# A change to a kernel

A Trainium2 kernel in Tile for eight cores. Each change is traced through the code before it is run; then its result is given, and at the end why.

## The inputs

From the reference program:

~~~python
D_MODEL = 1024
BATCH = 1
SEQ = 2048
DEPTH = 2
N_META = 16
BLOCK = 128
META_PAD = BLOCK - N_META
HEAD_DIM = 64
ROPE_THETA = 10000.0
NORM_EPS = 1e-6
NEG_INF = -1e30
SWA_HEADS = D_MODEL // (2 * HEAD_DIM)
SWA_KV_HEADS = SWA_HEADS // 4
SWA_GROUP = SWA_HEADS // SWA_KV_HEADS
SWA_WINDOW = 128
SWA_WIDTH = SWA_HEADS * HEAD_DIM
SWA_KV_WIDTH = SWA_KV_HEADS * HEAD_DIM
CONV_CHANNELS = D_MODEL // 2
CONV_WIDTH = 31
CONV_LN_EPS = 1e-5
SB_HEADS = D_MODEL // HEAD_DIM
SB_WIDTH = SB_HEADS * HEAD_DIM
AB_SPLITS = (SWA_WIDTH, SWA_KV_WIDTH, SWA_KV_WIDTH, SWA_WIDTH, 2 * CONV_CHANNELS, CONV_CHANNELS)
AB_IN = sum(AB_SPLITS)
AB_MIX = SWA_WIDTH + CONV_CHANNELS
SB_SPLITS = (SB_WIDTH, SB_WIDTH, SB_WIDTH, SB_WIDTH)
SB_IN = sum(SB_SPLITS)
N_EVEN = (DEPTH + 1) // 2
N_ODD = DEPTH // 2
kernel_name = "hybrid_swa_conformer_stickbreaking_trunk"
_drawn_inputs = setup_float32
def setup_float32(seed: int = 0) -> dict:
    key = jax.random.key(0)
    ks = jax.random.split(key, 16)
    f32 = jnp.float32
    nrm = lambda k, s: jax.random.normal(k, s, dtype=f32)
    return {
        "x": nrm(ks[0], (BATCH, SEQ, D_MODEL)),
        "meta_tokens": nrm(ks[1], (N_META, D_MODEL)),
        "ab_pre_norm": 1.0 + 0.05 * nrm(ks[2], (N_EVEN, D_MODEL)),
        "ab_w_in": nrm(ks[3], (N_EVEN, D_MODEL, AB_IN)) * D_MODEL ** -0.5,
        "ab_sinks": nrm(ks[4], (N_EVEN, SWA_HEADS)),
        "ab_conv_w": nrm(ks[5], (N_EVEN, CONV_WIDTH, CONV_CHANNELS)) * CONV_WIDTH ** -0.5,
        "ab_conv_b": 0.02 * nrm(ks[6], (N_EVEN, CONV_CHANNELS)),
        "ab_conv_ln_g": 1.0 + 0.05 * nrm(ks[7], (N_EVEN, CONV_CHANNELS)),
        "ab_conv_ln_b": 0.02 * nrm(ks[8], (N_EVEN, CONV_CHANNELS)),
        "ab_w_pw2": nrm(ks[9], (N_EVEN, CONV_CHANNELS, CONV_CHANNELS)) * CONV_CHANNELS ** -0.5,
        "ab_w_out": nrm(ks[10], (N_EVEN, AB_MIX, D_MODEL)) * AB_MIX ** -0.5,
        "ab_post_norm": 1.0 + 0.05 * nrm(ks[11], (N_EVEN, D_MODEL)),
        "sb_pre_norm": 1.0 + 0.05 * nrm(ks[12], (N_ODD, D_MODEL)),
        "sb_w_in": nrm(ks[13], (N_ODD, D_MODEL, SB_IN)) * D_MODEL ** -0.5,
        "sb_w_out": nrm(ks[14], (N_ODD, SB_WIDTH, D_MODEL)) * SB_WIDTH ** -0.5,
        "sb_post_norm": 1.0 + 0.05 * nrm(ks[15], (N_ODD, D_MODEL)),
    }
def setup_float32(seed=0):
    import zlib
    import numpy as np
    out = dict(_drawn_inputs(seed))
    spreads = {}
    factors = {'ab_sinks': 8.0, 'ab_conv_ln_b': 3.337}
    for name, (base, spread) in spreads.items():
        noise = np.random.default_rng([zlib.crc32(name.encode()), seed]).standard_normal(out[name].shape)
        drawn = base * np.exp(spread * noise) if base else spread * noise
        out[name] = __import__('jax').numpy.asarray(drawn.astype(out[name].dtype))
    for name, factor in factors.items():
        out[name] = (out[name] * factor).astype(out[name].dtype)
    return out
def setup_inputs():
    return {k: jnp.asarray(v).astype(jnp.bfloat16) for k, v in setup_float32(0).items()}
~~~

## The kernel

This version passes the check below. Parts that the changes do not touch are left out, as marked.

~~~python
from contextlib import ExitStack
import numpy as np
import ml_dtypes
import concourse.bass as bass
import concourse.tile as tile
from concourse import mybir
from concourse.kernels.custom_comms.mesh import tile_mesh_allgather_device
from concourse.libnrt import PhysicalAddress
from concourse.replica_groups import get_dma_mask_from_physical, logical_to_physical_core_id
F32 = mybir.dt.float32
BF = mybir.dt.bfloat16
I32 = mybir.dt.int32
ACT = mybir.ActivationFunctionType
ALU = mybir.AluOpType
AX = mybir.AxisListType
GROUPS = [list(range(8))]
NEG = -1e30
LEFT = 2.0 ** -36
def input_shard_spec():
    return {}
def _consts():
    bf = ml_dtypes.bfloat16
# ... lines 23 to 25 left out
    for r in range(8):
        pos = np.concatenate([16 + 256 * r - 128 + np.arange(384), np.arange(16)]).astype(np.float64)
        ang = inv[:, None] * pos[None, :]
        rope[r, :, 0] = np.tile(np.cos(ang), (4, 1))
        rope[r, :, 1] = np.tile(np.sin(ang), (4, 1))
# ... lines 31 to 64 left out
def _peer(arm, rank):
    phys = logical_to_physical_core_id(arm.logical - arm.logical % 8 + rank)
    return PhysicalAddress.from_phys(phys), get_dma_mask_from_physical(arm.pa.phys, phys)
def _engines_from(arm, rank):
    phys = logical_to_physical_core_id(arm.logical - arm.logical % 8 + rank)
    return bin(get_dma_mask_from_physical(phys, arm.pa.phys)).count("1")
def kernel(tc, ins, outs):
    nc = tc.nc
    out = outs[0]
    C = _consts()
# ... lines 75 to 77 left out
    POOL, SP = mybir.EngineType.Pool, mybir.EngineType.SP
    gath_in = nc.dram_tensor("gath_in", [2, 128, 1024], BF)
    gath = nc.dram_tensor("gath", [9, 2, 128, 1024], BF)
    cwdram = nc.dram_tensor("cwdram", [4, 8, 512], BF)
    ubd = [nc.dram_tensor("ubd%d" % j, [256, 336], BF) for j in range(2)]
    import contextlib
    with contextlib.ExitStack() as st:
        cpool = st.enter_context(tc.sbuf_pool(name="const", bufs=1))
        keep = st.enter_context(tc.sbuf_pool(name="keep", bufs=1))
        psA = st.enter_context(tc.psum_pool(name="psA", bufs=2))
        psB = st.enter_context(tc.psum_pool(name="psB", bufs=1))
        psT = st.enter_context(tc.psum_pool(name="psT", bufs=1))
        l0 = contextlib.ExitStack()
        xp = l0.enter_context(tc.sbuf_pool(name="xp", bufs=1))
        xin = xp.tile([128, 3, 1024], BF, name="xin")
        xm = xp.tile([16, 1024], BF, name="xm")
# ... lines 94 to 97 left out
        packa = cpool.tile([128, 304], BF, name="packa")
        nc.scalar.dma_start(out=packa[:], in_=cd["packa"][:, :])
        ident, rotT, cmask, mm = packa[:, 0:128], packa[:, 128:256], packa[:, 256:288], packa[0:16, 288:304]
        vecs = cpool.tile([28, 128], BF, name="vecs")
# ... lines 102 to 105 left out
        sink = cpool.tile([128, 8], BF, name="sink")
# ... lines 107 to 111 left out
        wq = win.tile([128, 8, 768], BF, name="wq")
        wglu = win.tile([128, 8, 1024], BF, name="wglu")
        wga = win.tile([128, 8, 512], BF, name="wga")
        wgb = win.tile([128, 8, 512], BF, name="wgb")
        packb = cpool.tile([128, 1474], BF, name="packb")
# ... lines 117 to 122 left out
        cwr = cpool.tile([128, 4, 32], BF, name="cwr")
        nc.sync.dma_start(out=wga[:], in_=w_in_d[:, :, 768:1280])
        nc.sync.dma_start(out=wgb[:], in_=w_in_d[:, :, 2304:2816])
        wpw = w0.tile([128, 4, 512], BF, name="wpw")
        wo0 = w0.tile([128, 8, 1024], BF, name="wo0")
        gpost = cpool.tile([128, 2, 1024], BF, name="gpost")
        w1d = ins["sb_w_in"][0].rearrange("(c p) n -> p c n", p=128)
        mhalf = cpool.tile([128, 4], F32, name="mhalf")
        nc.gpsimd.memset(mhalf[:], -0.5)
        onesb = cpool.tile([128, 128], BF, name="onesb")
        nc.vector.memset(onesb[:], 1.0)
        onesf = cpool.tile([128, 128], F32, name="onesf")
        identf = cpool.tile([128, 128], F32, name="identf")
        flag = cpool.tile([128, 2], F32, name="flag")
        kT1 = keep.tile([128, 3, 8, 128], BF, name="kT1")
        v1 = keep.tile([128, 3, 1024], BF, name="v1")
        mtu = keep.tile([128, 8, 16], BF, name="mtu")
        mt = keep.tile([128, 8, 128], BF, name="mt")
        vec = cpool.tile([128, 28], F32, name="vec")
        GAB, CB, LG, LB, GSB = 0, 8, 12, 16, 20
        def rstd_of(dst, ss, n, p=128):
            t = keep.tile([128, 4], F32, name="rs_tmp", tag="rs_tmp", bufs=4)
            nc.vector.tensor_scalar(t[:p, :n], ss, 1.0 / 1024, 1e-6, ALU.mult, ALU.add)
            nc.gpsimd.tensor_tensor(dst, t[:p, :n], mhalf[:p, :n], ALU.pow)
        a0 = l0.enter_context(tc.sbuf_pool(name="a0", bufs=1))
        hnT = a0.tile([128, 8, 400], BF, name="hnT")
        sq = a0.tile([128, 1024], BF, name="sq")
        ss0 = a0.tile([128, 4], F32, name="ss0")
        rs0 = a0.tile([128, 4], F32, name="rs0")
        nc.vector.memset(ss0[:], 1.0)
        def proj(ps, w, col, t0, t1, rhs=hnT):
            for c in range(8):
                nc.tensor.matmul(ps, w(c, col), rhs[:, c, t0:t1], start=(c == 0), stop=(c == 7))
        def w_lin(t):
            return lambda c, col: t[:, c, col:col + 128]
        qT = a0.tile([128, 4, 272], BF, name="qT")
        kT = a0.tile([128, 2, 400], BF, name="kT")
        def rope_out(dst, ps, t0, t1, n):
            qb = a0.tile([128, 400], BF, name="qb", tag="qb", bufs=2)
            nc.scalar.copy(qb[:, :n], ps)
            ps2 = psB.tile([128, 512], F32, name="ps2", tag="b")
            nc.tensor.matmul(ps2[:, :n], rotT, qb[:, :n], start=True, stop=True)
            t1_ = a0.tile([128, 400], BF, name="r1", tag="r1", bufs=2)
            t2_ = a0.tile([128, 400], BF, name="r2", tag="r2", bufs=2)
            nc.vector.tensor_tensor(t1_[:, :n], qb[:, :n], rope[:, 0, t0:t1], ALU.mult)
            nc.vector.tensor_tensor(t2_[:, :n], ps2[:, :n], rope[:, 1, t0:t1], ALU.mult)
            nc.vector.tensor_tensor(dst, t1_[:, :n], t2_[:, :n], ALU.add)
        ub = a0.tile([128, 4, 336], BF, name="ub")
        nc.vector.memset(ub[:, :, 286:316], 0.0)
        nc.vector.memset(ub[:, :, 332:336], 0.0)
        xs4 = a0.tile([128, 16, 330], BF, name="xs4")
        def f_q(i):
            ps = psA.tile([128, 512], F32, name="psq", tag="a")
            proj(ps[:, :272], w_lin(wq), 128 * i, 128, 400)
            rope_out(qT[:, i, :], ps[:, :272], 128, 400, 272)
        v0 = a0.tile([128, 4, 128], BF, name="v0")
        wkd = a0.tile([128, 8, 2, 2, 64], BF, name="wkd")
        xt = [(xin[:, 1, :], 128, 128), (xin[:, 2, :], 128, 256), (xm[:], 16, 384), (xin[:, 0, :], 128, 0)]
        ET = mybir.EngineType
        with tc.manual_schedule(engines={ET.PE, ET.DVE, ET.Pool, ET.Activation, ET.SP}):
            vps = psT.tile([128, 152], BF, name="vps", tag="t")
# ... lines 184 to 188 left out
            def x_out(i, tp):
                t, p, c0 = xt[i]
                nc.vector.tensor_tensor(hnT[:, 0:5, c0:c0 + p], tp[:, 0:5, :p], vec[:, GAB:GAB + 5].unsqueeze(2).to_broadcast([128, 5, p]), ALU.mult)
                for c in range(5, 8):
                    nc.scalar.activation(hnT[:, c, c0:c0 + p], tp[:, c, :p], ACT.Copy, scale=vec[:, GAB + c:GAB + c + 1])
            prev = None
            for i, (t, p, c0) in enumerate(xt):
                xn = a0.tile([128, 1024], BF, name="xn", tag="xn", bufs=2)
                nc.vector.tensor_scalar(xn[:p, :], t, rs0[:p, i:i + 1], None, ALU.mult)
                tp = psA.tile([128, 8, 128], BF, name="tp", tag="a")
# ... lines 199 to 203 left out
            x_out(3, prev)
            nc.gpsimd.tensor_copy(wkd[:, :, :, 0, :], wq[:, :, 512:640].rearrange("p c (k d) -> p c k d", k=2))
            nc.vector.tensor_copy(wkd[:, :, :, 1, :], wq[:, :, 512:640].rearrange("p c (k d) -> p c k d", k=2))
            f_q(0)
            for k in range(2):
                ps = psA.tile([128, 512], F32, name="psk", tag="a")
                proj(ps[:, :400], lambda c, kk: wkd[:, c, kk].rearrange("p a d -> p (a d)"), k, 0, 400)
                rope_out(kT[:, k, :], ps[:, :400], 0, 400, 400)
            ps = psA.tile([128, 512], F32, name="psv", tag="a")
            for t in range(4):
                p = 128 if t < 3 else 16
                for c in range(8):
                    nc.tensor.matmul(ps[:p, 128 * t:128 * t + 128], hnT[:, c, 128 * t:128 * t + p], wq[:, c, 640:768], start=(c == 0), stop=(c == 7))
            nc.scalar.copy(v0[:, 0:3, :], ps[:, 0:384].rearrange("p (t d) -> p t d", t=3))
            nc.scalar.copy(v0[:16, 3, :], ps[:16, 384:512])
            for o, (k, n) in list(zip(vo, vl))[1:]:
                nc.scalar.dma_start(out=vecs[o:o + n, :], in_=ins[k][0, :].rearrange("(c p) -> c p", p=128))
# ... lines 221 to 226 left out
            for j, k in enumerate(("ab_post_norm", "sb_post_norm")):
                nc.sync.dma_start(out=gpost[:, j, :], in_=ins[k][0, :].partition_broadcast(128))
            nc.gpsimd.memset(onesf[:], 1.0)
            nc.gpsimd.memset(kT1[:, 0], 0.0)
            nc.gpsimd.memset(v1[:, 0], 0.0)
            nc.gpsimd.memset(mt[:], 0.0)
            nc.gpsimd.tensor_copy(identf[:], ident)
            nc.gpsimd.tensor_copy(flag[:], packb[:, 1344:1346])
        def f_vec():
            vps = psT.tile([128, 152], BF, name="vps", tag="t")
            nc.tensor.transpose(vps[:, 0:28], vecs[:], ident[0:28, 0:28])
            nc.vector.tensor_copy(vec[:, 8:28], vps[:, 8:28])
        def f_glu(i):
            psb = psA.tile([128, 512], F32, name="psgb", tag="a")
            proj(psb[:, :302], w_lin(wglu), 512 + 128 * i, 98, 400)
            tb = a0.tile([128, 302], BF, name="tb", tag="tb", bufs=2)
            nc.scalar.activation(tb[:], psb[:, :302], ACT.Tanh, scale=0.5)
            psa = psA.tile([128, 512], F32, name="psga", tag="a")
# ... lines 245 to 255 left out
        ga = a0.tile([128, 4, 272], BF, name="ga")
        gb = a0.tile([128, 4, 272], BF, name="gb")
        def f_gate(w, g, i):
            ps = psA.tile([128, 512], F32, name="psg", tag="a")
            proj(ps[:, :272], w_lin(w), 128 * i, 128, 400)
            tg = a0.tile([128, 272], BF, name="tg", tag="tg", bufs=2)
            nc.scalar.activation(tg[:], ps[:, :272], ACT.Tanh, scale=0.5)
            nc.vector.scalar_tensor_tensor(g[:, i, :], tg[:], 1.0, ps[:, :272], ALU.add, ALU.mult)
        mixT = a0.tile([128, 8, 272], BF, name="mixT")
        nsink = cpool.tile([128, 8], F32, name="nsink")
        nc.vector.tensor_scalar(nsink[:], sink[:], -1.0, None, ALU.mult)
        state = {}
        def at_a(i, qb):
# ... lines 269 to 272 left out
            sc = psB.tile([128, 2, 512], F32, name="sc", tag="b2", bufs=2)
            for h in range(2):
                r = slice(64 * h, 64 * h + 64)
                nc.tensor.matmul(sc[:np_, h, 0:16], qT[r, i, q0:q0 + np_], kT[r, kv, 384:400], start=True, stop=(qb < 2), skip_group_check=True)
                if qb < 2:
                    nc.tensor.matmul(sc[:, h, 16:272], qT[r, i, q0:q0 + 128], kT[r, kv, q0:q0 + 256], start=True, stop=False, skip_group_check=True)
            for h in range(2):
                if qb < 2:
                    nc.tensor.matmul(sc[:, h, 16:272], ident, m0[:, qb, 16:272], start=False, stop=True, skip_group_check=True)
                else:
                    nc.tensor.matmul(sc[:16, h, 0:16], ident[0:16, 0:16], mm, start=False, stop=True, skip_group_check=True)
            nm = a0.tile([128, 2], F32, name="nm", tag="nm", bufs=3)
            nc.vector.tensor_reduce(nm[:np_], sc[:np_, :, 0:nk], AX.X, ALU.max, negate=True)
            m_ = a0.tile([128, 2], F32, name="m_", tag="m_", bufs=3)
            ns = nsink[:np_, 2 * i:2 * i + 2]
            nc.vector.scalar_tensor_tensor(m_[:np_], nm[:np_], 0.125, ns, ALU.mult, ALU.min)
            p_ = a0.tile([128, 2, 272], BF, name="p_", tag="p_", bufs=3)
            rsum = a0.tile([128, 4], F32, name="rsum", tag="rsum", bufs=3)
            dsk = a0.tile([128, 2], F32, name="dsk", tag="dsk", bufs=3)
# ... lines 292 to 296 left out
            rd = a0.tile([128, 2], F32, name="rd", tag="rd", bufs=3)
# ... lines 298 to 301 left out
        def at_b(i, qb):
            p_ = state[i, qb]
            np_ = 128 if qb < 2 else 16
            tp = psT.tile([128, 2, 3, 128], BF, name="tpp", tag="t")
            pT = a0.tile([128, 2, 3, 128], BF, name="pT", tag="pT", bufs=2)
            for h in range(2):
                nc.tensor.transpose(tp[:16, h, 0, :np_], p_[:np_, h, 0:16], ident[:np_, :np_])
                if qb < 2:
                    nc.tensor.transpose(tp[:, h, 1, :], p_[:, h, 16:144], ident)
                    nc.tensor.transpose(tp[:, h, 2, :], p_[:, h, 144:272], ident)
            nc.scalar.copy(pT[:16, :, 0, :np_], tp[:16, :, 0, :np_])
            if qb < 2:
                nc.vector.tensor_copy(pT[:, :, 1:3, :], tp[:, :, 1:3, :])
            state[i, qb] = pT
        def at_c(i, qb):
            pT = state.pop((i, qb))
            vr = slice(64 * (i // 2), 64 * (i // 2) + 64)
            np_ = 128 if qb < 2 else 16
            q0 = 128 * qb
            o = psB.tile([128, 512], F32, name="o0", tag="b")
            for h in range(2):
                r = slice(64 * h, 64 * h + 64)
                nc.tensor.matmul(o[r, 0:np_], v0[0:16, 3, vr], pT[:16, h, 0, :np_], start=True, stop=(qb == 2))
                if qb < 2:
                    nc.tensor.matmul(o[r, 0:128], v0[:, qb, vr], pT[:, h, 1, :], start=False, stop=False)
                    nc.tensor.matmul(o[r, 0:128], v0[:, qb + 1, vr], pT[:, h, 2, :], start=False, stop=True)
            nc.vector.scalar_tensor_tensor(mixT[:, i, q0:q0 + np_], o[:, 0:np_], 0.5, ga[:, i, q0:q0 + np_], ALU.mult, ALU.mult)
        yb = a0.tile([128, 4, 272], BF, name="yb")
        cws = a0.tile([128, 8, 16], F32, name="cws")
        cwd = a0.tile([128, 16, 8, 32], BF, name="cwd")
        def f_cw():
            tpw = psT.tile([128, 128], BF, name="tpw", tag="t")
            nc.tensor.transpose(tpw[:], cwr[:].rearrange("p s c -> p (s c)"), ident)
            nc.scalar.copy(cws[:].rearrange("p q g -> p (q g)"), tpw[:])
            nc.gpsimd.memset(cws[96:128, 7, :], 0.0)
        def f_cwd(i):
            nc.gpsimd.tensor_tensor(
                cwd[:, 4 * i:4 * i + 4],
                cmask.unsqueeze(1).unsqueeze(1).to_broadcast([128, 4, 8, 32]),
                cws[:].rearrange("p q g -> p g q")[:, 4 * i:4 * i + 4].unsqueeze(3).to_broadcast([128, 4, 8, 32]), ALU.mult)
        def f_conv(i):
            ps = psA.tile([128, 512], F32, name="psc", tag="a")
            for q in range(8):
                for g in range(4):
                    nc.tensor.matmul(ps[32 * g:32 * g + 32, :302], cwd[:, 4 * i + g, q, :], xs4[:, 4 * i + g, 4 * q:4 * q + 302], start=(q == 0), stop=(q == 7), skip_group_check=True, tile_position=(0, 32 * g))
            nc.scalar.activation(yb[:, i, 0:256], ps[:, 0:256], ACT.Identity, bias=vec[:, CB + i:CB + i + 1])
            nc.scalar.activation(yb[:, i, 256:272], ps[:, 286:302], ACT.Identity, bias=vec[:, CB + i:CB + i + 1])
        mean = a0.tile([128, 272], BF, name="mean")
        xc = a0.tile([128, 4, 272], BF, name="xc")
        sqc = a0.tile([128, 4, 272], BF, name="sqc")
        c2 = a0.tile([128, 4, 272], BF, name="c2")
        def f_ln1():
            mps = psA.tile([128, 512], F32, name="mps", tag="a")
            for i in range(4):
                nc.tensor.matmul(mps[:, :272], onesb[:], yb[:, i, :], start=(i == 0), stop=(i == 3))
            nc.scalar.activation(mean[:], mps[:, :272], ACT.Copy, scale=1.0 / 512)
            nc.vector.tensor_tensor(xc[:], yb[:], mean[:].unsqueeze(1).to_broadcast([128, 4, 272]), ALU.subtract)
            nc.vector.tensor_tensor(sqc[:], xc[:], xc[:], ALU.mult)
        def f_ln2():
            vps2 = psB.tile([128, 512], F32, name="vps2", tag="b")
# ... lines 362 to 365 left out
            var = a0.tile([128, 4], F32, name="var")
            nc.gpsimd.memset(var[:], 1.0)
            nc.vector.tensor_scalar(var[:, 0:2], vps2[:, 0:2], 1.0 / 512, 1e-5, ALU.mult, ALU.add)
            nc.vector.tensor_scalar(var[:16, 2:3], vps2[:16, 2:3], 1.0 / 512, 1e-5, ALU.mult, ALU.add)
            rv = a0.tile([128, 4], F32, name="rv")
            nc.gpsimd.tensor_tensor(rv[:, 0:3], var[:, 0:3], mhalf[:, 0:3], ALU.pow)
            rb = psA.tile([128, 512], F32, name="rb", tag="a")
            for t in range(3):
                p = 128 if t < 2 else 16
                dg = a0.tile([128, 128], F32, name="dg", tag="dg", bufs=2)
                nc.vector.tensor_scalar(dg[:p, :p], identf[:p, :p], rv[:p, t:t + 1], None, ALU.mult)
                nc.tensor.matmul(rb[:, 128 * t:128 * t + p], onesf[:p, :], dg[:p, :p], start=True, stop=True)
            state["rb"] = rb
        def f_ln3():
            rb = state["rb"]
            nc.vector.tensor_tensor(xc[:], xc[:], rb[:, 0:272].unsqueeze(1).to_broadcast([128, 4, 272]), ALU.mult)
            for i in range(4):
                nc.vector.tensor_scalar(xc[:, i, :], xc[:, i, :], vec[:, LG + i:LG + i + 1], vec[:, LB + i:LB + i + 1], ALU.mult, ALU.add)
            for i in range(2):
                nc.scalar.activation(sqc[:, 2 * i:2 * i + 2], xc[:, 2 * i:2 * i + 2], ACT.Tanh, scale=0.5)
                nc.vector.scalar_tensor_tensor(c2[:, 2 * i:2 * i + 2], sqc[:, 2 * i:2 * i + 2], 1.0, xc[:, 2 * i:2 * i + 2], ALU.add, ALU.mult)
        def f_ln4():
            for j in range(4):
                ps = psA.tile([128, 512], F32, name="psp", tag="a")
                for i in range(4):
                    nc.tensor.matmul(ps[:, :272], wpw[:, i, 128 * j:128 * j + 128], c2[:, i, :], start=(i == 0), stop=(i == 3))
                nc.vector.scalar_tensor_tensor(mixT[:, 4 + j, :], ps[:, :272], 0.25, gb[:, j, :], ALU.mult, ALU.mult)
        ys = {}
        def wout0(t, cs):
            p = 128 if t < 2 else 16
            if t not in ys:
                ys[t] = psB.tile([128, 2, 512], F32, name="y", tag="b2", bufs=2)
            for n in range(2):
                for c in cs:
                    nc.tensor.matmul(ys[t][:p, n, :], mixT[:, c, 128 * t:128 * t + p], wo0[:, c, 512 * n:512 * n + 512], start=(c == 0), stop=(c == 7), skip_group_check=True)
        units = [(i, qb) for i in range(4) for qb in (0, 1, 2)]
        F = lambda f, *a: (lambda: f(*a))
# ... lines 403 to 427 left out
        wl1 = st.enter_context(tc.sbuf_pool(name="wl1", bufs=1, side="right", reuse_waits="tile"))
        w1 = [wl1.tile([128, 8, 1024], BF, name="w1_%d" % j) for j in range(3)]
        for j in (1, 0, 2):
            nc.sync.dma_start(out=w1[j][:], in_=w1d[:, :, 1024 * j:1024 * (j + 1)])
        wout0(1, range(4))
        f_ln4()
        wout0(0, range(4))
        h1 = keep.tile([128, 2, 1024], F32, name="h1")
        h1nT = keep.tile([128, 8, 256], BF, name="h1nT")
        st1 = keep.tile([128, 16], F32, name="st1")
        hds = {}
        def n_a(t):
            p = 128 if t < 2 else 16
            y = ys[t][:p].rearrange("p a b -> p (a b)")
            sqt = a0.tile([128, 1024], BF, name="sqt", tag="sqt", bufs=2)
            nc.scalar.activation(sqt[:p], y, ACT.Square, accum_out=st1[:p, 4 * t:4 * t + 1])
            rstd_of(st1[:p, 4 * t + 1:4 * t + 2], st1[:p, 4 * t:4 * t + 1], 1, p)
        def n_b(t):
            p = 128 if t < 2 else 16
            y = ys[t][:p].rearrange("p a b -> p (a b)")
            yg = a0.tile([128, 1024], F32, name="yg", tag="yg", bufs=2)
            if t == 2:
                hds[2] = a0.tile([16, 1024], F32, name="hm")
            hd, xs = (h1[:, t, :], xin[:, 1 + t, :]) if t < 2 else (hds[2][:], xm[:])
            hds[t] = hd
            sqt = a0.tile([128, 1024], BF, name="sqt", tag="sqt", bufs=2)
            s2 = a0.tile([128, 2], F32, name="s2", tag="s2", bufs=2)
            for n in range(2):
                cs = slice(512 * n, 512 * n + 512)
                nc.vector.scalar_tensor_tensor(yg[:p, cs], y[:, cs], st1[:p, 4 * t + 1:4 * t + 2], gpost[:p, 0, cs], ALU.mult, ALU.mult)
                nc.vector.tensor_tensor(hd[:, cs], yg[:p, cs], xs[:, cs], ALU.add)
                nc.scalar.activation(sqt[:p, cs], hd[:, cs], ACT.Square, accum_out=s2[:p, n:n + 1])
            nc.vector.tensor_tensor(st1[:p, 4 * t + 2:4 * t + 3], s2[:p, 0:1], s2[:p, 1:2], ALU.add)
            rstd_of(st1[:p, 4 * t + 3:4 * t + 4], st1[:p, 4 * t + 2:4 * t + 3], 1, p)
        def n_c(t):
            p = 128 if t < 2 else 16
            hn = a0.tile([128, 1024], BF, name="hn", tag="hn", bufs=2)
            rs = st1[:p, 4 * t + 3:4 * t + 4]
            nc.scalar.activation(hn[:p, 0:512], hds[t][:, 0:512], ACT.Copy, scale=rs)
            nc.vector.tensor_scalar(hn[:p, 512:1024], hds[t][:, 512:1024], rs, None, ALU.mult)
            tp = psT.tile([128, 8, 128], BF, name="tp1", tag="t")
            for c in range(8):
                nc.tensor.transpose(tp[:, c, :p], hn[:p, 128 * c:128 * c + 128], ident[:p, :p])
            k = 3 if t < 2 else 0
            dst = h1nT[:, :, 128 * t:128 * t + 128] if t < 2 else mtu[:]
            nc.vector.tensor_tensor(dst[:, k:8], tp[:, k:8, :p], vec[:, GSB + k:GSB + 8].unsqueeze(2).to_broadcast([128, 8 - k, p]), ALU.mult)
            for c in range(k):
                nc.scalar.activation(dst[:, c], tp[:, c, :], ACT.Copy, scale=vec[:, GSB + c:GSB + c + 1])
        wout0(1, range(4, 8))
        n_a(1)
        wout0(0, range(4, 8))
        n_a(0)
        n_b(1)
        n_b(0)
        n_c(1)
        n_c(0)
        wout0(2, range(8))
        n_a(2)
        n_b(2)
        n_c(2)
        nc.vector.tensor_scalar(mt[:, :, 112:128], mtu[:], flag[:, 1:2], None, ALU.mult)
        l0.close()
        wl3 = st.enter_context(tc.sbuf_pool(name="wl3", bufs=1))
        wg1 = wl3.tile([128, 8, 1024], BF, name="wg1")
        nc.sync.dma_start(out=wg1[:], in_=w1d[:, :, 3072:4096])
        wo1 = wl3.tile([128, 8, 1024], BF, name="wo1")
        nc.sync.dma_start(out=wo1[:], in_=ins["sb_w_out"][0].rearrange("(c p) n -> p c n", p=128))
        a1 = st.enter_context(tc.sbuf_pool(name="a1", bufs=1))
        qT1 = a1.tile([128, 8, 256], BF, name="qT1")
        gT1 = a1.tile([128, 8, 256], BF, name="gT1")
        one_c = a1.tile([128, 4, 257], BF, name="one_c")
        nc.gpsimd.memset(one_c[:], 0.0)
        nc.gpsimd.memset(one_c[:, :, 256:257], 1.0)
        wts = []
        for b in range(3):
            wt = a1.tile([128, 4, 257], F32, name="wt%d" % b)
            nc.gpsimd.memset(wt[:, :, 256:257], 0.0)
            wts.append(wt)
        def kown(i, t):
            ps = psA.tile([128, 512], F32, name="psk1", tag="a")
            proj(ps[:, :128], w_lin(w1[1]), 128 * i, 128 * t, 128 * t + 128, h1nT)
            nc.scalar.copy(kT1[:, 1 + t, i, :], ps[:, :128])
        def qown(i):
            ps = psA.tile([128, 512], F32, name="psq1", tag="a")
            proj(ps[:, :256], w_lin(w1[0]), 128 * i, 0, 256, h1nT)
            nc.scalar.copy(qT1[:, i, :], ps[:, :256])
        def vown(t, ns=(0, 1)):
            for n in ns:
                ps = psA.tile([128, 512], F32, name="psv1", tag="a")
                for c in range(8):
                    nc.tensor.matmul(ps[:], h1nT[:, c, 128 * t:128 * t + 128], w1[2][:, c, 512 * n:512 * n + 512], start=(c == 0), stop=(c == 7))
                nc.scalar.copy(v1[:, 1 + t, 512 * n:512 * n + 512], ps[:])
        def gproj(i):
            ps = psA.tile([128, 512], F32, name="psg1", tag="a")
            proj(ps[:, :256], w_lin(wg1), 128 * i, 0, 256, h1nT)
            sg = a1.tile([128, 256], BF, name="sg", tag="sg", bufs=2)
            nc.scalar.activation(sg[:], ps[:, :256], ACT.Sigmoid)
            nc.vector.tensor_tensor(gT1[:, i, :], sg[:], ps[:, :256], ALU.mult)
        def kmeta():
            ps = psA.tile([128, 512], F32, name="pskm", tag="a")
            for i in range(8):
                proj(ps[:, 16 * i:16 * i + 16], w_lin(w1[1]), 128 * i, 112, 128, mt)
            kx = kT1[:, 0, :, 112:128]
            nc.vector.tensor_tensor(kx, kx, ps[:, 0:128].rearrange("p (i t) -> p i t", i=8), ALU.add)
        def vmeta():
            ps = psA.tile([128, 512], F32, name="psvm", tag="a")
            for i in range(8):
                proj(ps[:, 16 * i:16 * i + 16], w_lin(w1[2]), 128 * i, 112, 128, mt)
            nc.scalar.copy(vt[:, :, 112:128], ps[:, 0:128].rearrange("p (i t) -> p i t", i=8))
            tp = psT.tile([128, 8, 128], BF, name="tpv", tag="t")
            for i in range(8):
                nc.tensor.transpose(tp[:, i, :], vt[:, i, :], ident)
            nc.vector.tensor_tensor(v1[:, 0], v1[:, 0], tp[:].rearrange("p i t -> p (i t)"), ALU.add)
        pl = a1.tile([128, 2, 16], F32, name="pl")
        avs = {}
        cnt = [0]
        dummy = a1.tile([1, 1], F32, name="dummy")
        fl = a1.tile([128, 4], F32, name="fl")
        fli = a1.tile([1, 2], I32, name="fli")
        def older_flag():
            nc.vector.tensor_reduce(fl[:, 0:2], pl[:], AX.X, ALU.max)
            nc.vector.scalar_tensor_tensor(fl[:, 2:3], fl[:, 0:1], flag[:, 0:1], fl[:, 1:2], ALU.mult, ALU.max)
            nc.vector.tensor_scalar(fl[:, 3:4], fl[:, 2:3], LEFT, None, ALU.is_gt)
            fp = psT.tile([1, 1], F32, name="fp", tag="t")
            nc.tensor.matmul(fp[:], onesf[:, 0:1], fl[:, 3:4], start=True, stop=True)
            nc.vector.tensor_copy(fli[:, 0:1], fp[:])
            return nc.values_load(fli[0:1, 0:1], min_val=0, max_val=128)
        def older_keys(qb, some):
            qs = slice(128 * qb, 128 * qb + 128)
            D = lambda a, n: bass.ds(a, n)
            def keys(K, V, nk, bias):
                n1 = nk + 1
                with tc.For_i(0, 4, 1) as g:
                    z = psB.tile([128, 4, 256], F32, name="zf", tag="b2", bufs=2)
                    qk = a1.tile([128, 2, 2, 128], BF, name="qk", tag="qk")
                    nc.vector.tensor_copy(qk[:, 0], qT1[:, D(2 * g, 2), qs])
                    nc.vector.tensor_copy(qk[:, 1, :, :nk], K[:, D(2 * g, 2), :])
                    for hh in range(4):
                        r = slice(64 * (hh // 2), 64 * (hh // 2) + 64)
                        nc.tensor.matmul(z[:, hh, :nk], qk[r, 0, hh % 2, :], qk[r, 1, hh % 2, :nk], start=True, stop=True, skip_group_check=True)
                    w = a1.tile([128, 4 * 257], F32, name="wf", tag="P", bufs=2)[:, 0:4 * n1]
                    P = a1.tile([128, 4 * 257], F32, name="Pf", tag="P", bufs=2)[:, 0:4 * n1]
                    d = a1.tile([128, 1024], F32, name="df", tag="yg1", bufs=1)[:, 0:4 * n1]
                    w4, P4, d4 = (t.rearrange("p (a t) -> p a t", a=4) for t in (w, P, d))
                    nc.vector.memset(w, 0.0)
                    nc.scalar.activation(w4[:, :, 0:nk], z[:, :, 0:nk], ACT.Sigmoid, scale=-0.125, bias=bias)
                    nc.vector.memset(d, 0.0)
                    left = pl[:, qb, D(4 * g, 4)]
                    nc.vector.tensor_copy(d4[:, :, nk], left)
                    nc.vector.tensor_tensor_scan(P[:, ::-1], w[:, ::-1], d[:, ::-1], 1.0, ALU.mult, ALU.add)
                    nc.vector.tensor_copy(left, P4[:, :, 0])
                    a_ = a1.tile([128, 4, 128], BF, name="af", tag="af", bufs=1)
                    nc.vector.tensor_tensor(a_[:, :, 0:nk], P4[:, :, 1:n1], P4[:, :, 0:nk], ALU.subtract)
                    tp = psT.tile([128, 4, 128], BF, name="tpf", tag="t")
                    for hh in range(4):
                        nc.tensor.transpose(tp[:nk, hh, :], a_[:, hh, 0:nk], ident)
                    aT = a1.tile([128, 4, 128], BF, name="aTf", tag="aTf", bufs=1)
                    nc.scalar.copy(aT[:nk], tp[:nk])
                    vg = a1.tile([128, 256], BF, name="vg", tag="vg")
                    nc.vector.tensor_copy(vg[:nk], V[:nk, D(256 * g, 256)])
                    o = psB.tile([128, 2, 128], F32, name="of", tag="b")
                    for ii in range(2):
                        for hh in range(2):
                            nc.tensor.matmul(o[64 * hh:64 * hh + 64, ii, :], vg[:nk, 128 * ii + 64 * hh:128 * ii + 64 * hh + 64], aT[:nk, 2 * hh + ii, :], start=True, stop=True, skip_group_check=True)
                    t_ = a1.tile([128, 2, 128], F32, name="tf", tag="tf")
                    nc.vector.tensor_tensor(t_[:], o[:], gT1[:, D(2 * g, 2), qs], ALU.mult)
                    m = mix1[:, D(2 * g, 2), qs]
                    nc.vector.tensor_tensor(m, m, t_[:], ALU.add)
            def kv(h, nk):
                K = a1.tile([128, 8, 128], BF, name="Kf", tag="sqt1", bufs=1)
                V = a1.tile([128, 1024], BF, name="Vf", tag="Vf", bufs=1)
                with tc.For_i(0, 8, 1) as i:
                    ps = psA.tile([128, 512], F32, name="pskf", tag="a")
                    for c in range(8):
                        nc.tensor.matmul(ps[:, :nk], w1[1][:, c, D(128 * i, 128)], h[:, c, :], start=(c == 0), stop=(c == 7))
                    nc.scalar.copy(K[:, D(i, 1), :nk].rearrange("p a t -> p (a t)"), ps[:, :nk])
                    ps = psA.tile([128, 512], F32, name="psvf", tag="a")
                    for c in range(8):
                        nc.tensor.matmul(ps[:nk, 0:128], h[:, c, :], w1[2][:, c, D(128 * i, 128)], start=(c == 0), stop=(c == 7))
                    nc.scalar.copy(V[:nk, D(128 * i, 128)], ps[:nk, 0:128])
                return K[:, :, :nk], V
            with tc.If(some > 0), tc.For_i(0, 17, 1) as j:
                t = (32 - j) % 17
                fb = a1.tile([128, 2], F32, name="fb", tag="fb")
                nc.sync.dma_start(out=fb[:], in_=cd["fbias"][bass.ds(pid * 17 + t, 1)].rearrange("o p u -> (o p) u"))
                h = a1.tile([128, 8, 128], BF, name="hf", tag="vt")
                nc.sync.dma_start(out=h[:].rearrange("p c t -> p (c t)"), in_=gath[:, :, :, :].rearrange("r u p f -> (r u) p f")[bass.ds(t, 1)].rearrange("o p f -> (o p) f"))
                K, V = kv(h, 128)
                keys(K, V, 128, fb[:, qb:qb + 1])
        og1 = w1[0]
        og0 = a1.tile([128, 2, 8, 512], BF, name="og0")
        def sb_a(g, qb):
            z = psB.tile([128, 4, 256], F32, name="z", tag="b2", bufs=2)
            for hh in range(4):
                i, r = 2 * g + hh % 2, slice(64 * (hh // 2), 64 * (hh // 2) + 64)
                nc.tensor.matmul(z[:, hh, :], qT1[r, i, 128 * qb:128 * qb + 128], kT1[r, qb:qb + 2, i, :], start=True, stop=(qb == 1), skip_group_check=True)
                if qb == 0:
                    nc.tensor.matmul(z[:, hh, 0:128], onesb[r, :], pad[r, :], start=False, stop=True, skip_group_check=True)
            w = wts[cnt[0] % 3]
            cnt[0] += 1
            nc.scalar.activation(w[:, :, 0:256], z[:], ACT.Sigmoid, scale=-0.125)
            nc.gpsimd.affine_select(out=w[:, :, 128:256], in_=w[:, :, 128:256], pattern=[[0, 4], [-1, 128]], compare_op=ALU.is_gt, fill=1.0, base=0, channel_multiplier=1)
            P = a1.tile([128, 4, 257], F32, name="P", tag="P", bufs=2)
            flat = lambda t: t[:].rearrange("p a t -> p (a t)")[:, ::-1]
            nc.vector.tensor_tensor_scan(flat(P), flat(w), flat(one_c), 1.0, ALU.mult, ALU.add)
            a_ = a1.tile([128, 4, 256], BF, name="a_", tag="a_", bufs=3)
            nc.vector.tensor_tensor(a_[:], P[:, :, 1:257], P[:, :, 0:256], ALU.subtract)
            nc.vector.tensor_copy(pl[:, qb, 4 * g:4 * g + 4], P[:, :, 0])
            avs[g, qb] = a_
        def sb_b(g, qb):
            a_ = avs[g, qb]
            tp = psT.tile([128, 4, 2, 128], BF, name="tpa", tag="t")
            for hh in range(4):
                for b in range(2):
                    nc.tensor.transpose(tp[:, hh, b, :], a_[:, hh, 128 * b:128 * b + 128], ident)
            aT = a1.tile([128, 4, 2, 128], BF, name="aT", tag="aT", bufs=4)
            nc.scalar.copy(aT[:], tp[:])
            avs[g, qb] = aT
        mix1 = a1.tile([128, 8, 256], BF, name="mix1")
        def sb_c(g, qb):
            aT = avs.pop((g, qb))
            o = psB.tile([128, 2, 128], F32, name="o1", tag="b")
            for ii in range(2):
                i = 2 * g + ii
                for hh in range(2):
                    r = slice(64 * hh, 64 * hh + 64)
                    for b in range(2):
                        nc.tensor.matmul(o[r, ii, :], v1[:, qb + b, 128 * i + 64 * hh:128 * i + 64 * hh + 64], aT[:, 2 * hh + ii, b, :], start=(b == 0), stop=(b == 1), skip_group_check=True)
            nc.vector.tensor_tensor(mix1[:, 2 * g:2 * g + 2, 128 * qb:128 * qb + 128], o[:], gT1[:, 2 * g:2 * g + 2, 128 * qb:128 * qb + 128], ALU.mult)
        vt = a1.tile([128, 8, 128], BF, name="vt", tag="vt")
        nc.vector.memset(vt[:], 0.0)
        mtp = a1.tile([128, 8, 128], BF, name="mtp", tag="ot", bufs=2)
        nc.vector.memset(mtp[:], 0.0)
        nc.vector.tensor_copy(mtp[:, :, 112:128], mtu[:])
        nc.sync.dma_start(out=gath[8, 0], in_=mtp[:].rearrange("p c t -> p (c t)"))
        pool_order = ExitStack()
        pool_order.enter_context(tc.manual_schedule(engines={POOL, mybir.EngineType.DVE}))
        with tc.collective(replica_groups=GROUPS, shared_outs=[kT1[:, 0], v1[:, 0]], sems=2, alternate_barrier_sems=True) as cc:
            def send_halo(sem, dst, src):
                for arm in tc.SwitchCoreId([POOL], n=128):
                    r = arm.logical % 8
                    if r < 7:
                        pa, mask = _peer(arm, r + 1)
                        cc.remote_dma(dst, src, remote_sem=sem, pid=pa.pnc, routing_id=pa.rid, dma_engine_mask=mask)
                    else:
                        cc.wait_entry_barrier(synchronizes=[dst])
                    if r > 0:
                        cc.wait_inc(sem, _engines_from(arm, r - 1), acquire=[dst])
            for i in range(8):
                kown(i, 1)
            send_halo(cc.sems[0], kT1[:, 0].rearrange("p i t -> p (i t)"), kT1[:, 2].rearrange("p i t -> p (i t)"))
            for i in range(8):
                qown(i)
                kown(i, 0)
                if i == 0:
                    nc.scalar.activation(dummy[:], qT1[0:1, 0, 0:1], ACT.Sigmoid)
                if i % 2:
                    sb_a(i // 2, 1)
            kmeta()
            sb_a(0, 0)
            vown(1)
            send_halo(cc.sems[1], v1[:, 0], v1[:, 2])
        for t in range(2):
            nc.sync.dma_start(out=gath_in[t].rearrange("p (c t) -> p c t", c=8), in_=h1nT[:, :, 128 * t:128 * t + 128])
        tile_mesh_allgather_device(tc, gath[0:8], gath_in[:, :, :], replica_groups=GROUPS)
        sb_b(0, 1)
        sb_a(1, 0)
        vown(0, (0,))
        sb_b(1, 1)
        vown(0, (1,))
        sb_a(2, 0)
        sb_b(2, 1)
        ys1 = {}
        def wout1(t, n, cs=range(8)):
            if t not in ys1:
                ys1[t] = psB.tile([128, 2, 512], F32, name="y1", tag="b2", bufs=2)
            for c in cs:
                nc.tensor.matmul(ys1[t][:, n, :], mix1[:, c, 128 * t:128 * t + 128], wo1[:, c, 512 * n:512 * n + 512], start=(c == 0), stop=(c == 7), skip_group_check=True)
        def post1(t):
            y = ys1[t]
            sqt = a1.tile([128, 1024], BF, name="sqt1", tag="sqt1", bufs=1)
            ssf = a1.tile([128, 4], F32, name="ssf", tag="ssf", bufs=2)
            yf = y[:].rearrange("p a b -> p (a b)")
            for n in range(2):
                cs = slice(512 * n, 512 * n + 512)
                nc.scalar.activation(sqt[:, cs], yf[:, cs], ACT.Square, accum_out=ssf[:, 2 + n:3 + n])
            nc.vector.tensor_tensor(ssf[:, 0:1], ssf[:, 2:3], ssf[:, 3:4], ALU.add)
            rstd_of(ssf[:, 1:2], ssf[:, 0:1], 1)
            yg = a1.tile([128, 1024], F32, name="yg1", tag="yg1", bufs=1)
            ot = a1.tile([128, 1024], BF, name="ot", tag="ot", bufs=2)
            for n in range(2):
                cs = slice(512 * n, 512 * n + 512)
                nc.vector.scalar_tensor_tensor(yg[:, cs], yf[:, cs], ssf[:, 1:2], gpost[:, 1, cs], ALU.mult, ALU.mult)
                nc.vector.tensor_tensor(ot[:, cs], yg[:, cs], h1[:, t, cs], ALU.add)
                if t == 0 or n == 1:
                    collect(t, ot, slice(512 * n * (1 - t), 512 * n + 512), n * (1 - t))
        gproj(0)
        sb_b(3, 1)
        gproj(1)
        sb_a(3, 0)
        sb_c(0, 1)
        gproj(2)
        sb_b(0, 0)
        gproj(3)
        sb_c(1, 1)
        with tc.collective(replica_groups=GROUPS, shared_outs=[og0[:], og1[:]], sems=3) as cc:
            def collect(t, ot, cs, piece):
                land = (og0[:, piece], og1[:])[t]
                slot = (lambda r: og0[:, piece, r, :], lambda r: og1[:, r, :])[t]
                sem = cc.sems[2 * t + piece]
                for arm in tc.SwitchCoreId([POOL, SP], n=128):
                    r = arm.logical % 8
                    if r:
                        pa, mask = _peer(arm, 0)
                        cc.remote_dma(slot(r), ot[:, cs], remote_sem=sem, pid=pa.pnc, routing_id=pa.rid, dma_engine_mask=mask)
                    else:
                        cc.wait_entry_barrier(synchronizes=[land])
                        cc.wait_inc(sem, sum(_engines_from(arm, s) for s in range(1, 8)), acquire=[land])
                        dst = out[0].rearrange("(r t p) d -> t p r d", t=2, p=128)[t, :, :, cs]
                        nc.sync.dma_start(out=dst[:, 0, :], in_=ot[:, cs])
                        nc.sync.dma_start(out=dst[:, 1:8, :], in_=land[:, 1:8, :])
            gproj(4)
            sb_b(1, 0)
            gproj(5)
            sb_c(2, 1)
            vmeta()
            sb_b(2, 0)
            gproj(6)
            some = older_flag()
            gproj(7)
            sb_c(3, 1)
            sb_b(3, 0)
            pool_order.close()
            older_keys(1, some)
            wout1(1, 0)
            sb_c(0, 0)
            wout1(1, 1)
            sb_c(1, 0)
            sb_c(2, 0)
            sb_c(3, 0)
            older_keys(0, some)
            post1(1)
            wout1(0, 0)
            wout1(0, 1)
            post1(0)
~~~

## The check

Each version is built for the chip and then run in the instruction-level simulator with its race detector on. The run must end, and the outputs must be finite and agree with the reference within bounds. A version can fail by a data race, a semaphore race, a deadlock, NaN or inf, wrong values, a read of memory that it has not written, or a refusal by the build. The simulator fills memory that was never written with NaN and refuses most reads of bytes that still belong to an earlier tile. Tile gives a tile its slot at its first write; tiles of one tag take their slots in the order in which the code first writes them, while other ready work may be reordered; a deadlock over slots is found when the kernel is built.

## Change 1, to the kernel above

~~~diff
--- before.py
+++ after.py
@@ -522,7 +522,9 @@
             proj(ps[:, :256], w_lin(wg1), 128 * i, 0, 256, h1nT)
             sg = a1.tile([128, 256], BF, name="sg", tag="sg", bufs=2)
             nc.scalar.activation(sg[:], ps[:, :256], ACT.Sigmoid)
-            nc.vector.tensor_tensor(gT1[:, i, :], sg[:], ps[:, :256], ALU.mult)
+            gx = a1.tile([128, 256], F32, name="gx", tag="gx", bufs=2)
+            nc.scalar.copy(gx[:], ps[:, :256])
+            nc.gpsimd.tensor_tensor(gT1[:, i, :], sg[:], gx[:], ALU.mult)
         def kmeta():
             ps = psA.tile([128, 512], F32, name="pskm", tag="a")
             for i in range(8):
@@ -644,16 +646,17 @@
             nc.scalar.copy(aT[:], tp[:])
             avs[g, qb] = aT
         mix1 = a1.tile([128, 8, 256], BF, name="mix1")
-        def sb_c(g, qb):
-            aT = avs.pop((g, qb))
-            o = psB.tile([128, 2, 128], F32, name="o1", tag="b")
-            for ii in range(2):
-                i = 2 * g + ii
-                for hh in range(2):
-                    r = slice(64 * hh, 64 * hh + 64)
-                    for b in range(2):
-                        nc.tensor.matmul(o[r, ii, :], v1[:, qb + b, 128 * i + 64 * hh:128 * i + 64 * hh + 64], aT[:, 2 * hh + ii, b, :], start=(b == 0), stop=(b == 1), skip_group_check=True)
-            nc.vector.tensor_tensor(mix1[:, 2 * g:2 * g + 2, 128 * qb:128 * qb + 128], o[:], gT1[:, 2 * g:2 * g + 2, 128 * qb:128 * qb + 128], ALU.mult)
+        def sb_c(u, qb):
+            o = psB.tile([128, 4, 128], F32, name="o1", tag="b")
+            for g in (2 * u, 2 * u + 1):
+                aT = avs.pop((g, qb))
+                for ii in range(2):
+                    i = 2 * g + ii
+                    for hh in range(2):
+                        r = slice(64 * hh, 64 * hh + 64)
+                        for b in range(2):
+                            nc.tensor.matmul(o[r, i % 4, :], v1[:, qb + b, 128 * i + 64 * hh:128 * i + 64 * hh + 64], aT[:, 2 * hh + ii, b, :], start=(b == 0), stop=(b == 1), skip_group_check=True)
+            nc.vector.tensor_tensor(mix1[:, 4 * u:4 * u + 4, 128 * qb:128 * qb + 128], o[:], gT1[:, 4 * u:4 * u + 4, 128 * qb:128 * qb + 128], ALU.mult)
         vt = a1.tile([128, 8, 128], BF, name="vt", tag="vt")
         nc.vector.memset(vt[:], 0.0)
         mtp = a1.tile([128, 8, 128], BF, name="mtp", tag="ot", bufs=2)
@@ -681,9 +684,10 @@
                 kown(i, 0)
                 if i == 0:
                     nc.scalar.activation(dummy[:], qT1[0:1, 0, 0:1], ACT.Sigmoid)
+                if i == 5:
+                    kmeta()
                 if i % 2:
                     sb_a(i // 2, 1)
-            kmeta()
             sb_a(0, 0)
             vown(1)
             send_halo(cc.sems[1], v1[:, 0], v1[:, 2])
@@ -725,11 +729,15 @@
         sb_b(3, 1)
         gproj(1)
         sb_a(3, 0)
+        sb_b(0, 0)
+        for i in range(2, 6):
+            gproj(i)
         sb_c(0, 1)
-        gproj(2)
-        sb_b(0, 0)
-        gproj(3)
+        gproj(6)
+        gproj(7)
         sb_c(1, 1)
+        sb_b(1, 0)
+        some = older_flag()
         with tc.collective(replica_groups=GROUPS, shared_outs=[og0[:], og1[:]], sems=3) as cc:
             def collect(t, ot, cs, piece):
                 land = (og0[:, piece], og1[:])[t]
@@ -746,27 +754,17 @@
                         dst = out[0].rearrange("(r t p) d -> t p r d", t=2, p=128)[t, :, :, cs]
                         nc.sync.dma_start(out=dst[:, 0, :], in_=ot[:, cs])
                         nc.sync.dma_start(out=dst[:, 1:8, :], in_=land[:, 1:8, :])
-            gproj(4)
-            sb_b(1, 0)
-            gproj(5)
-            sb_c(2, 1)
-            vmeta()
-            sb_b(2, 0)
-            gproj(6)
-            some = older_flag()
-            gproj(7)
-            sb_c(3, 1)
-            sb_b(3, 0)
             pool_order.close()
             older_keys(1, some)
             wout1(1, 0)
+            vmeta()
+            wout1(1, 1)
+            post1(1)
+            sb_b(2, 0)
             sb_c(0, 0)
-            wout1(1, 1)
+            sb_b(3, 0)
             sb_c(1, 0)
-            sb_c(2, 0)
-            sb_c(3, 0)
             older_keys(0, some)
-            post1(1)
             wout1(0, 0)
             wout1(0, 1)
             post1(0)
~~~

### Trace

1. The diff, in order.
 - `gproj`: new F32 tile `gx`, tag "gx", bufs=2, filled by ACT from PSUM. The multiply into `gT1` moves from DVE to Pool.
 - `sb_c(u, qb)`: one `o` of [128, 4, 128] F32 in psB tag "b" now covers two g. It pops two `aT` and makes one multiply over four columns of `mix1`.
 - `kmeta()` moves to i == 5 of the loop, before `sb_a(2, 1)`. It touches psA "a" and `kT1[:, 0, :, 112:128]`.
 - Before the second collective: `sb_b(0, 0)`, all `gproj`, `sb_c(0, 1)`, `sb_c(1, 1)`, `sb_b(1, 0)`, `older_flag()`. Tags "t", "a", "b", "aT" are involved.
 - Inside it: `older_keys(1)` now precedes `vmeta()`, `post1(1)`, `sb_b(2, 0)`, `sb_b(3, 0)` and `sb_c(., 0)`. Tags "vt", "a", "t", "b2", "ot", "yg1", "sqt1" are involved.

2. `gproj`. Is the Pool multiply legal? Its operands are `sg` (SBUF bf16), `gx` (SBUF F32) and `gT1` (SBUF bf16). None is in PSUM, which the Trainium skill's PSUM page forbids to GpSimd. `nc.scalar.copy(gx[:], ps[:, :256])` writes all 256 columns before the read. Both reads of `ps` are on ACT. Closed.

3. Space. `gx` adds 2 x 1024 = 2048 bytes.
 - a1: qT1 4096, gT1 4096, one_c 2080, wts 12384, sg 1024, small tiles about 320, qk 1024, P 8256, yg1 4096, af 1024, aTf 1024, vg 512, tf 1024, sqt1 2048, Vf 2048, vt 2048, og0 16384, a_ 6144, aT 8192, mix1 4096, ot 4096, gx 2048. The sum is about 88064.
 - wl3 32768, wl1 49152, keep about 27072, and the printed const tiles about 9728.
 - Total is about 206784, against about 208 KiB. About 6 KB remain for unprinted tiles, so no overflow is shown.

4. `sb_c` PSUM. 4 x 128 x 4 = 2048 bytes is exactly one bank. Does a later `start=True` damage an earlier group? Each (g, ii, hh) group issues b=0 with start and then b=1 with stop before the next group opens. `start` clears bits, not data, so finished columns keep their values. For u=1, g=2 and 3 give i = 4..7, and `i % 4` gives 0..3, matching `mix1[:, 4:8]` and `gT1[:, 4:8]`. Closed.

5. Are the inputs of `sb_c` complete? `sb_c(0, 1)` reads gT1 0..3 after gproj 0..5. `sb_c(1, 1)` reads gT1 4..7 after gproj(7). Both read `v1[:, 1]` and `v1[:, 2]`, written by `vown(0)` and `vown(1)`. `sb_c(0, 0)` takes aT(0,0) and aT(1,0). `sb_c(1, 0)` takes aT(2,0) and aT(3,0), both after their `sb_b`. Closed.

6. Tag "aT", bufs=4. Tiles (0,1), (1,1), (2,1), (3,1) fill the slots, and `sb_b(0, 0)` is a fifth before any `sb_c`. Does this lock?
 - The copy `nc.scalar.copy(aT[:], tp[:])` for (0,0) needs the slot of (0,1), freed by the matmuls of `sb_c(0, 1)`.
 - ACT and PE are outside the manual schedule (POOL and DVE only), so gproj's ACT work and those matmuls can go ahead.
 - `tpa` for (0,0) holds the single psT slot meanwhile, but gproj uses psA and `sb_c` uses psB "b".
 - `sb_b` has no DVE or Pool instruction.
 The dependency goes one way. Later, (1,0) takes the slot of (1,1), also freed by `sb_c(0, 1)`, and (2,0) and (3,0) follow `sb_c(1, 1)`. Closed.

7. Tag "a_", bufs=3. The eighth tile, a_(3,0), needs a_(0,0) read by the transposes of `sb_b(0, 0)`. Those need only the psT slot after tpa(3,1), not an aT slot. DVE is held at `sb_a(3, 0)` only until then, and no DVE work is needed by those transposes beyond a_(0,0) itself. Closed.

8. `kmeta` at i == 5. Does it race with the halo or block it? `send_halo(cc.sems[0], ...)` precedes the loop, and its `cc.wait_inc(..., acquire=[dst])` covers `kT1[:, 0]`, so the DVE add follows arrival. The send source is `kT1[:, 2]`, complete after `kown(i, 1)`. The DVE queue may stand at the add until data arrives, but the sends form the line r to r+1 and need no DVE work after it. `sb_a(2, 1)` and `sb_a(3, 1)` read `kT1[:, 1:3]`, and `sb_a(0, 0)` still comes after `kmeta`. Closed.

9. `older_flag` earlier. It reads all of `pl`, and all eight `sb_a` calls precede it. `fp` takes psT after tpa(1,0), whose copy waits on step 6's release. Closed.

10. `vmeta` after `older_keys(1, some)`. Who holds tag "vt"? The outer tile is `vt = a1.tile([128, 8, 128], BF, name="vt", tag="vt")`, in a pool with `bufs=1`, and it is first written by `nc.vector.memset(vt[:], 0.0)`. Its last accesses are in `vmeta`: `nc.scalar.copy(vt[:, :, 112:128], ...)` and `nc.tensor.transpose(tp[:, i, :], vt[:, i, :], ident)`. `older_keys` opens `h = a1.tile([128, 8, 128], BF, name="hf", tag="vt")`, first written by the load from `gath`. One slot thus serves both. Before the change `vmeta` ran ahead of `older_keys(1)`, so `vt` was finished. Now `h` of the first `older_keys` needs the slot while `vt` still has accessors after the whole If.

11. Could the scheduler hoist `vmeta` ahead of the If, since manual order ended at `pool_order.close()`? `vmeta` first writes `psvm`, psA tag "a". Inside the block, `kv` first writes `pskf` and `psvf` of the same tag, earlier in code. Tiles of one tag are first written in code order, so `psvm` comes after `pskf`. The `pskf` matmul reads `h[:, c, :]`. The chain is:
 - write of `h` waits for the release of `vt`;
 - that release waits for `vmeta`'s transposes;
 - those wait for the ACT copy out of `psvm`;
 - `psvm` waits its turn behind `pskf`;
 - `pskf` waits for `h`.
 The chain closes. `tpv` behind `tpf` in psT "t" gives a second such chain. The If is also one scheduling unit, so `vmeta` cannot enter it between these instructions. The runtime value of `some` is irrelevant, because the slot is assigned at build.

12. The rest. `post1(1)` before `older_keys(0)`: tags "sqt1" and "yg1" are used one after another, and "ot" has two slots, with `mtp` finished after its DMA. `y1` for t=1 leaves the second "b2" slot to `zf`. `wout1(1, .)` reads `mix1` of qb=1 after both `sb_c(., 1)` and `older_keys(1)`. `vmeta` precedes `sb_c(0, 0)`, so `v1[:, 0]` would be right. No further fault.

13. Weighing. Steps 2 to 9 and 12 close. Steps 10 and 11 give a circular wait over the one "vt" slot that no allowed reordering removes, and it is met while the kernel is being built. The forecast is a deadlock over slots, found at build time, with `hf` waiting for `vt`.

Verdict before the run: it deadlocks (chance of passing: 4 in 100).

### Result

The version deadlocked.

~~~text
concourse.bass_interp.DeadlockException: Deadlock detected!
Tile hf_2731 (needed by I-2716, BassTileConditionalBlock from kernel.py::611) is waiting for a slot of tag 'vt' of pool 'a1' (bufs=1); all of that tag's slots are held by vt_1501.
If the tiles on a line above must be live at the same time, raise bufs= for their tag or give some of them another tag.
Core 0, ins I-2816, InstMatmult from kernel.py::709 deadlocked waiting for instruction I-2814, InstTensorTensor from kernel.py::597 to complete in instruction I-2816
Core 0, ins I-2816, InstMatmult from kernel.py::709 deadlocked waiting for instruction I-2783, InstMatmult from kernel.py::569 to start in instruction I-2816
Core 0, ins I-2817, InstMatmult from kernel.py::709 deadlocked waiting for instruction I-2814, InstTensorTensor from kernel.py::597 to complete in instruction I-2817
Core 0, ins I-2817, InstMatmult from kernel.py::709 deadlocked waiting for instruction I-2783, InstMatmult from kernel.py::569 to start in instruction I-2817
Core 0, ins I-2817, InstMatmult from kernel.py::709 deadlocked waiting for instruction I-2816, InstMatmult from kernel.py::709 to start in instruction I-2817
Core 0, ins I-2818, InstMatmult from kernel.py::709 deadlocked waiting for instruction I-2817, InstMatmult from kernel.py::709 to start in instruction I-2818
Core 0, ins I-2819, InstMatmult from kernel.py::709 deadlocked waiting for instruction I-2818, I
~~~

## Trying a fix

Steps 10 and 11 found this: hf_2731, needed by conditional block I-2716, waits for the one slot of tag 'vt' in a1, held by vt_1501. A repair can finish vt before the block; moving vmeta() there costs no SBUF, unlike another slot or tag.

~~~diff
--- before.py
+++ after.py
@@ -756,7 +756,7 @@
                         nc.sync.dma_start(out=dst[:, 1:8, :], in_=land[:, 1:8, :])
             pool_order.close()
+            vmeta()
             older_keys(1, some)
             wout1(1, 0)
-            vmeta()
             wout1(1, 1)
             post1(1)
~~~

The transposes of vt now precede the first write of hf, and psvm and tpv take their slots before pskf and tpf, so both chains of step 11 open. No tile is added. The v1[:, 0] update still precedes sb_c(0, 0). The remaining risk is a fault the deadlock hid, chiefly post1(1) with its collect now ahead of the loops of older_keys(0), or the larger SBUF total with gx. It shows no fault in the printed code. Chance of passing: 84 in 100.

The patched version passed the check.

The run confirms that `vmeta()` ahead of `older_keys(1, some)` removes the deadlock, with the rest of the change in place; the patched version was not run on a chip. The patch cures the fault. It gives up one part of the change, the place of `vmeta()` after `wout1(1, 0)`, where its work could follow the older keys. A tag of its own for the outer `vt` or for `hf` is another place to mend, at 2048 bytes per partition; no run shown tests it.

## Why change 1 failed

The rule that decides is that tiles of one tag share `bufs` slots, and a slot passes on only after its holder's last access. It comes from what the check states about Tile and from the message. Before the change, `vmeta()` stood in the code ahead of `older_keys(1, some)`, so the outer `vt` had been read for the last time before `h` was first written.

On a chip. The build stops while the instructions are being ordered, so no program exists and nothing reaches a chip.

The trace in hindsight. Steps 10 and 11 decided it: the shared "vt" slot, then the chain that bars `vmeta` from going first.

The space total in step 3 rested on unprinted tiles. The patched version adds no tile and passes, which settles that doubt, and those on "aT", "a_" and the full-bank `o1`.

To carry over. When a block's last use of a tile is moved past code that first writes another tile of the same tag, check that the tag has a slot for both, and whether other shared tags stop the scheduler from restoring the old order.
